# A change to a kernel

A Trainium2 kernel in raw Bass. Each change is traced through the code before it is run; then its result is given, and at the end why.

## The inputs

From the reference program:

~~~python
D_MODEL = 1024
BATCH = 1
SEQ = 512
DEPTH = 1
DEC_BATCH = 8
DEC_SEQ = 4
PAST_LEN = 4096
PAGE_SIZE = 128
RET_HEADS = 4
RET_DK = 128
RET_DV = 128
GLA_HEADS = 4
GLA_DK = 64
GLA_DV = 128
GLA_GATE_RANK = 16
GLA_GATE_TAU = 16.0
D_FF = 2816
CONV_WIDTH = 3
CHUNK = 64
ROPE_BASE = 10000.0
EPS = 1e-6
SPLIT_SIZES = (RET_HEADS * RET_DK, RET_HEADS * RET_DK, RET_HEADS * RET_DV, RET_HEADS * RET_DV,
               GLA_HEADS * GLA_DK, GLA_HEADS * GLA_DK, GLA_HEADS * GLA_DV, GLA_HEADS * GLA_DV,
               GLA_GATE_RANK, D_MODEL, D_MODEL)
D_IN = (2 * RET_HEADS * RET_DK + 2 * RET_HEADS * RET_DV + 2 * GLA_HEADS * GLA_DK
        + 2 * GLA_HEADS * GLA_DV + GLA_GATE_RANK + 2 * D_MODEL)
kernel_name = 'hybrid_retention_gla_convffn_step'
_drawn_inputs = setup_inputs
def setup_inputs(seed: int = 0) -> dict:
    key = jax.random.key(seed)
    ks = jax.random.split(key, 24)
    f32 = jnp.float32
    def nrm(k, shape, scale):
        return jax.random.normal(k, shape, f32) * scale
    def gain(k, shape):
        return 1.0 + 0.02 * jax.random.normal(k, shape, f32)
    return {
        'x_prompt': nrm(ks[0], (BATCH, SEQ, D_MODEL), 1.0),
        'x_sample': nrm(ks[1], (DEC_BATCH, DEC_SEQ, D_MODEL), 1.0),
        'state_ret': nrm(ks[2], (DEPTH, DEC_BATCH, RET_HEADS, RET_DK, RET_DV), 0.3),
        'state_gla': nrm(ks[3], (DEPTH, DEC_BATCH, GLA_HEADS, GLA_DK, GLA_DV), 0.3),
        'cache_conv': nrm(ks[4], (DEPTH, DEC_BATCH, CONV_WIDTH - 1, D_FF), 1.0),
        'ln1': gain(ks[5], (DEPTH, D_MODEL)),
        'w_in': nrm(ks[6], (DEPTH, D_MODEL, D_IN), D_MODEL ** -0.5),
        'w_gate_up': nrm(ks[7], (DEPTH, GLA_GATE_RANK, GLA_HEADS * GLA_DK), GLA_GATE_RANK ** -0.5),
        'b_gate_up': nrm(ks[8], (DEPTH, GLA_HEADS * GLA_DK), 0.1),
        'g_ret': gain(ks[9], (DEPTH, RET_HEADS * RET_DV)),
        'g_gla': gain(ks[10], (DEPTH, GLA_HEADS * GLA_DV)),
        'w_ret_out': nrm(ks[11], (DEPTH, RET_HEADS * RET_DV, D_MODEL), (RET_HEADS * RET_DV) ** -0.5),
        'w_gla_out': nrm(ks[12], (DEPTH, GLA_HEADS * GLA_DV, D_MODEL), (GLA_HEADS * GLA_DV) ** -0.5),
        'w_o': nrm(ks[13], (DEPTH, D_MODEL, D_MODEL), D_MODEL ** -0.5),
        'ln2': gain(ks[14], (DEPTH, D_MODEL)),
        'w_up': nrm(ks[15], (DEPTH, D_MODEL, 2 * D_FF), D_MODEL ** -0.5),
        'conv_w': nrm(ks[16], (DEPTH, CONV_WIDTH, D_FF), CONV_WIDTH ** -0.5),
        'conv_b': nrm(ks[17], (DEPTH, D_FF), 0.02),
        'w_down': nrm(ks[18], (DEPTH, D_FF, D_MODEL), D_FF ** -0.5),
        'ln_f': gain(ks[19], (D_MODEL,)),
    }
def setup_inputs(seed=0):
    import zlib
    import numpy as np
    out = dict(_drawn_inputs(seed))
    spreads = {}
    factors = {'g_ret': 8.0, 'g_gla': 8.0, 'ln2': 2.74, 'conv_b': 5.473, 'ln_f': 2.84}
    for name, (base, spread) in spreads.items():
        noise = np.random.default_rng([zlib.crc32(name.encode()), seed]).standard_normal(out[name].shape)
        drawn = base * np.exp(spread * noise) if base else spread * noise
        out[name] = __import__('jax').numpy.asarray(drawn.astype(out[name].dtype))
    for name, factor in factors.items():
        out[name] = (out[name] * factor).astype(out[name].dtype)
    return out
~~~

## The kernel

This version passes the check below. Parts that the changes do not touch are left out, as marked.

~~~python
from contextlib import ExitStack
import numpy as np
import concourse.bass as bass
from concourse import mybir
F32 = mybir.dt.float32
F32R = mybir.dt.float32r
U32 = mybir.dt.uint32
ALU = mybir.AluOpType
ACT = mybir.ActivationFunctionType
P = 128
D_MODEL, SEQ, DEC_BATCH, DEC_SEQ, PAST_LEN = 1024, 512, 8, 4, 4096
HEADS, RET_DK, DV, GLA_DK, RANK = 4, 128, 128, 64, 16
D_FF, CONV_WIDTH, CHUNK, EPS = 2816, 3, 64, 1e-6
NS = DEC_BATCH * DEC_SEQ
NT = SEQ + NS
HALF = NT // 2
NJ = SEQ // P
NC = SEQ // CHUNK
KD = D_MODEL // P
# ... lines 20 to 25 left out
HEAD_UNITS = [("gq", GQ), ("gk", GK), ("ga", GA), ("gv", GV), ("gv", GV + UC), ("rq", RQ), ("rq", RQ + UC),
              ("rk", RK), ("rk", RK + UC), ("rv", RV), ("rv", RV + UC), ("gg", GG), ("gg", GG + UC),
# ... lines 28 to 30 left out
U_UP = U_WO + 4
U_DOWN = U_UP + KF
U_END = U_DOWN + 12
# ... lines 34 to 40 stand in the diff
    c1[:, C1_ID:C1_ID + P] = np.eye(P)
    c1[:, C1_ONE:C1_ONE + P] = 1.0
    c1[:, C1_EPS] = EPS
    c2 = np.zeros((P, C2_N), np.float64)
    gamma = 1.0 - 2.0 ** (-5.0 - np.arange(HEADS))
    scale = RET_DK ** -0.5
    s = np.arange(NS)
# ... lines 48 to 62 stand in the diff
    half = RET_DK // 2
    inv = (10000.0 ** (-(np.arange(half, dtype=f) / f(half)).astype(np.float64))).astype(f)
    pos = np.concatenate([np.arange(SEQ), PAST_LEN + s % DEC_SEQ]).astype(f)
# ... lines 66 to 73 stand in the diff
    def did(self, ins):
        ins.then_inc(self.sem, 1)
        self.n += 1
    def wait(self):
        self.eng.wait_ge(self.sem, self.off + self.n)
def aux_uses():
    names = ["ln1", ("x", NJ)] + [("x", j) for j in range(NJ)]
# ... lines 81 to 87 stand in the diff
        (4, 0): [("v", 1)], (4, 1): [("b", 0), ("v", 2), ("ex", 0)],
        (5, 0): [("v", 3)], (5, 1): [("kt", 0), ("gs", 0), ("rope", 0)],
        (6, 0): [("gu", 0), ("gt", 0), ("rope", 1)], (6, 1): [("go", 0), ("gx", 0), ("gw", 0), ("rope", 2)],
# ... lines 91 to 108 stand in the diff
    for u in range(U_GATE):
        for j in ((1,) if HEAD_UNITS[u][0] == "ga" else (0, 1)):
            order.append(("mt", u, j))
            if (u, j) == (1, 1):
                order.append(("rstd1",))
# ... lines 114 to 122 left out
def build(nc, A, O):
# ... lines 124 to 127 left out
    T = NT * 4
    def at(name, shape, off, dt=F32):
        return nc.alloc_sbuf_tensor_at(name, shape, dt, offset=base + off)
# ... lines 131 to 148 left out
    R = o + T
    qk = at("qk", [P, 2 * HEADS, NT], R)
    gqk = at("gqk", [P, 4, NT], R + 8 * T)
    sq8 = at("sq8", [P, KD, NT], R)
    vg_o = R + 12 * T
    VB = (NJ + 1) * HEADS * DV * 4
# ... lines 155 to 157 left out
    vr = at("vr", [P, NJ, HEADS * DV], vr_o)
    vrs = at("vrs", [NS, HEADS * DV], vr_o + NJ * 2048)
    C = vr_o + VB
# ... lines 161 to 164 left out
    cache = at("cache", [2 * DEC_BATCH, D_FF], C + (NJ + 1) * D_MODEL * 4)
# ... lines 166 to 168 left out
    gst = at("gst", [P, 2, NC, DV], g)
    az = at("az", [P, NJ, 256], g)
    azs = at("azs", [NS, 256], g + 4096); g += 8192
    s0g = at("s0g", [P, DEC_BATCH, DV], g); g += 4096
    ktn = at("ktn", [P, NJ, P], g); g += 2048
    kts = at("kts", [NS, P], g); g += 512
    gvm = at("gvm", [3 * NS, DEC_BATCH, DV], g, F32R); g += 4096
# ... lines 176 to 184 stand in the diff
    wg = at("wg", [32, 256], o + T)
    swp, rsn = at("swp", [P, NT], o + T + 1024), at("rsn", [P, NT], o + 2 * T + 1024)
    o += 8192
    sqt, acc = at("sqt", [P, NT], o), at("acc", [P, NT], o + T)
    vrow = at("vrow", [NV, P], o + 2 * T)
    lnrow = at("lnrow", [KD, P], C + 16 * T)
    ln1 = at("ln1", [P, KD], C + 16 * T + 512)
# ... lines 192 to 199 stand in the diff
    gsq, grs = at("gsq", [P, NT], o), at("grs", [P, NT], o + T)
    hsq = [sqt, gsq]
    o += 2 * T
    c2 = at("c2", [P, C2_N], o)
    o = (o + C2_N * 4 + 31) // 32 * 32
# ... lines 205 to 207 left out
    gv3 = at("gv3", [3 * NS, DV], o_sc + 2 * T, F32R)
    END = o + (KF * 18 * 4 + 31) // 32 * 32 + P * 4 + 2 * NS * 4
    assert base + END <= nc.sbuf_usable_end, (base + END, nc.sbuf_usable_end)
    rkn = at("rkn", [P, NJ, P], vg_o)
    rks = at("rks", [NS, P], vg_o + 2048)
    rvm = at("rvm", [3 * NS, DEC_BATCH, DV], vg_o + 2560, F32R)
    rv3 = at("rv3", [3 * NS, DV], vg_o + 7424, F32R)
    assert 7424 + DV * 4 <= VB
# ... lines 216 to 221 stand in the diff
    assert R + 2 * KD * T <= vr_o
    ghi = at("ghi", [P, KF, NT], R, F32R)
    glo = at("glo", [P, KF, NT], R + KF * T, F32R)
# ... lines 225 to 227 left out
    seqs = ext[:, 2 + SEQ:EXT].rearrange("p (b t) -> p b t", t=DEC_SEQ + 2)
    conv_seqs = cb[:, 2 + SEQ:EXT].rearrange("p (b t) -> p b t", t=DEC_SEQ + 2)[:, :, 0:DEC_SEQ]
    gl = [at(f"gl{i}", [P, NT], f + 4544 + i * T) for i in range(2)]
    assert f + 4544 + 2 * T <= o
# ... lines 232 to 239 left out
    def vec(i):
        return vecs[:, i:i + 1]
    mm = ctx.enter_context(nc.psum_tensor("mm", [P, 4, 512], F32))
    ax = ctx.enter_context(nc.psum_tensor("ax", [P, 4, 512], F32))
# ... lines 244 to 247 left out
    def bank(name, b):
        return ax[:, 2 * (USE[name] % 2) + b, :]
# ... lines 250 to 252 left out
    def sem(name):
        return ctx.enter_context(nc.semaphore(name))
# ... lines 255 to 281 left out
    osq_done, o_ready = sem("osq_done"), sem("o_ready")
    swapped, qk_ready = sem("swapped"), sem("qk_ready")
    dec_in = [sem(f"dec_in{i}") for i in range(2)]
# ... lines 285 to 290 stand in the diff
    cb_first, conv_done, gelu_done, gl_scaled, g_hi, g_lo = map(
        sem, ("cb_first", "conv_done", "gelu_done", "gl_scaled", "g_hi", "g_lo"))
    fin_ready, conv_out, y_done, y_done_a, y_out, y_out_a = map(
        sem, ("fin_ready", "conv_out", "y_done", "y_done_a", "y_out", "y_out_a"))
    block = ctx.enter_context(nc.Block())
    HALVES = (slice(0, HALF), slice(HALF, NT))
    PAIR = (slice(0, GLA_DK), slice(GLA_DK, P))
# ... lines 298 to 304 left out
    def aux_wait_filled(eng, name):
        k = USE[name]
        eng.wait_ge(aux_filled[k % 2], k // 2 + 1)
    def aux_wait_drained(eng, name):
        k = USE[name]
        eng.wait_ge(aux_drained[k % 2], k // 2 + 1)
    def aux_take(eng, name):
        k = USE[name]
        if k >= 2:
            eng.wait_ge(aux_drained[k % 2], k // 2)
    def filled_sem(name):
        return aux_filled[USE[name] % 2]
    def drained_sem(name):
        return aux_drained[USE[name] % 2]
# ... lines 319 to 327 left out
    def vdst(h):
        big, small = (vg, vgs) if h < HEADS else (vr, vrs)
# ... lines 330 to 332 left out
    def _(sp):
        sp.dma_start(c1[:, :], A["c1"]).then_inc(c1_in, 16)
        sp.dma_start(x_smp[:, :], A["x_sample"].rearrange("b t d -> (b t) d")).then_inc(x_in[NJ], 16)
# ... lines 336 to 382 left out
        aux_wait_drained(sp, ("tail", 2))
# ... lines 384 to 394 left out
    def _(pool):
        st = Steps(pool, pool_step)
        def spread(out, v3, v, h, ready, last_ready):
# ... lines 398 to 400 left out
            st.wait()
            st.did(pool.tensor_copy(v3[2 * NS:3 * NS, :], x))
            st.wait()
            st.did(pool.tensor_tensor(v3[NS:2 * NS, :], x, v3[0:NS, :].bitcast(F32), ALU.subtract))
            st.wait()
            pool.tensor_tensor(out[:, :, :], v3[:, :].bitcast(F32).unsqueeze(1).to_broadcast([3 * NS, DEC_BATCH, DV]),
                               c2[0:3 * NS, C2_BM:C2_BM + DEC_BATCH].unsqueeze(2).to_broadcast([3 * NS, DEC_BATCH, DV]),
                               ALU.mult).then_inc(ready, 1)
        def key_low(step, keys, n, spread_ready):
            pool.wait_ge(k3_high, n)
            pool.wait_ge(*spread_ready)
            aux_wait_drained(pool, step)
# ... lines 413 to 418 stand in the diff
        pool.dma_start(vrow[V_LNF:V_LNF + KD, :], A["ln_f"].rearrange("(r p) -> r p", p=P)).then_inc(vec_in, 16)
        pool.dma_start(vrow[V_CW:V_CW + 3 * KF, :], A["conv_w"][0].rearrange("i (r p) -> (i r) p", p=P)).then_inc(vec_in, 16)
# ... lines 421 to 423 left out
        pool.dma_start(cache[:, :], A["cache_conv"][0].rearrange("b r d -> (b r) d")).then_inc(cache_in, 16)
        pool.dma_start(c2[:, :], A["c2"]).then_inc(c2_in, 16)
        pool.dma_start(cosT[:, :], A["rope"][:, 0, :]).then_inc(rope_in, 16)
        pool.dma_start(sinT[:, :], A["rope"][:, 1, :]).then_inc(rope_in, 16)
        pool.dma_start(wg[0:RANK, :], A["w_gate_up"][0]).then_inc(wg_in, 16)
        pool.dma_start(wg[RANK:RANK + 1, :], A["b_gate_up"]).then_inc(wg_in, 16)
# ... lines 430 to 432 left out
        for s in ORDER:
            if s[0] == "ex":
                p = s[1]
                if p == 0:
                    aux_wait_drained(pool, ("x", NJ - 1))
# ... lines 438 to 444 stand in the diff
                    pool.wait_ge(c2_in, 16)
                    aux_wait_drained(pool, ("v", 0))
                    spread(gvm, gv3, vgs, 0, gvm_ready, (masks_clear, 5))
            elif s[0] == "kt":
                key_low(s, kts, s[1] + 1, (gvm_ready, 2 * s[1] + 1))
            elif s[0] == "gu":
                aux_wait_drained(pool, s)
# ... lines 452 to 454 left out
            elif s[0] == "gw":
                h = s[1]
                if h + 1 < HEADS:
                    aux_wait_filled(pool, s)
                    aux_wait_drained(pool, ("v", h + 1))
                    spread(gvm, gv3, vgs, h + 1, gvm_ready, (gvm_ready, h + 1))
                if h % 2 == 1:
                    aux_wait_drained(pool, s)
                    pool.dma_start(O[5][0, :, h - 1:h + 1].rearrange("b r c v -> (r c) b v"), s0g[:, :, :]
# ... lines 464 to 471 stand in the diff
                for h in range(2):
# ... lines 473 to 478 stand in the diff
            elif s[0] == "rw":
                h = s[1]
                if h + 1 < HEADS:
                    aux_wait_filled(pool, s)
                    aux_wait_drained(pool, ("v", HEADS + h + 1))
                    spread(rvm, rv3, vrs, h + 1, rvm_ready, (rvm_ready, h + 1))
                aux_wait_drained(pool, s)
# ... lines 486 to 493 stand in the diff
            elif s[0] == "rp":
                aux_wait_drained(pool, s)
                pool.dma_start(O[2][0, 0, s[1]], rst[:, :]).then_inc(rst_out, 16)
        with pool.Fori(0, KF // 2) as i:
            for j in range(2):
                t = i * 2 + j
                pool.wait_ge(conv_done, t + 1)
                pool.tensor_copy(seqs[:, :, 0:2].unsqueeze(1), pt[:, bass.ds(t, 1), 2:18].rearrange(
# ... lines 502 to 504 left out
                pool.tensor_copy(pt[:, bass.ds(t, 1), 0:2], ext[:, SEQ:SEQ + 2].unsqueeze(1)).then_inc(pool_step, 1)
                pool.tensor_copy(pt[:, bass.ds(t, 1), 2:18].rearrange("p o (b t) -> p o b t", t=2),
                                 seqs[:, :, DEC_SEQ:DEC_SEQ + 2].unsqueeze(1)).then_inc(ext_saved, 1)
            for j in range(2):
                pool.wait_ge(gelu_done, i * 2 + j + 1)
                pool.tensor_tensor(gl[j][:, :], gl[j][:, :], rstd[:, :], ALU.mult).then_inc(gl_scaled, 1)
        pool.wait_ge(gst_out, 32)
        pool.wait_ge(s0g_out, 32)
        pool.wait_ge(s0r_out[0], 32)
        pool.wait_ge(s0r_out[1], 32)
        pool.wait_ge(rst_out, 64)
    @block.scalar
    def _(act):
        st = Steps(act, act_step)
        def run(out, in_, func, done, **kw):
            return act.activation(out, in_, func, **kw).then_inc(done, 1)
# ... lines 521 to 525 left out
        act.dma_start(lnrow[:, :], A["ln1"][0].rearrange("(r p) -> r p", p=P)).then_inc(ln1_in, 16)
        aux_wait_filled(act, "ln1")
        run(ln1[:, :], bank("ln1", 0)[:, 0:KD], ACT.Copy, drained_sem("ln1"))
# ... lines 529 to 535 left out
        def root(name, width):
            aux_wait_filled(act, name)
            run(halves(rstd[:, :]), bank2(name), ACT.Sqrt, drained_sem(name), scale=1.0 / width, bias=eps)
        norms = 0
        for s in ORDER:
# ... lines 541 to 544 left out
            elif k == "n1":
                aux_wait_drained(act, "ln1")
                aux_wait_drained(act, ("x", NJ))
# ... lines 548 to 559 left out
                run(vecs[:, :], bank("vec", 0)[:, 0:NV], ACT.Copy, drained_sem("vec"))
# ... lines 561 to 563 left out
                    drained_sem("cache"))
# ... lines 565 to 572 left out
            elif k == "v":
                aux_wait_filled(act, s)
                big, small = vdst(s[1])
# ... lines 576 to 589 left out
            elif k == "ex":
# ... lines 591 to 593 left out
                run(bcum[:, SEQ:NT], bank(("b", p), 1)[:, 0:NS], ACT.Copy, drained_sem(("b", p)))
                if p == 1:
                    aux_wait_drained(act, ("gw", 1))
                    aux_wait_filled(act, ("gt", 0))
                aux_wait_drained(act, ("b", p))
# ... lines 599 to 602 left out
            elif k == "kt":
                p = s[1]
                aux_wait_filled(act, s)
                if p == 1:
                    aux_wait_filled(act, ("gw", 1))
# ... lines 608 to 610 left out
                run(kts[:, :], bank(s, 1)[0:NS, 0:P], ACT.Copy, drained_sem(s))
            elif k == "go":
# ... lines 613 to 615 left out
                run(gla_out(2 * p + 1)[:, 0:SEQ], bank(s, 1), ACT.Copy, drained_sem(s))
            elif k == "gx":
# ... lines 618 to 620 left out
                run(gla_out(2 * s[1] + 1)[:, SEQ:NT], bank(s, 0)[:, NS:2 * NS], ACT.Copy, drained_sem(s))
            elif k in ("gsq", "rsq"):
                aux_wait_drained(act, ("go", s[1] // 2) if k == "gsq" else ("ro", s[1]))
                if k == "gsq":
                    aux_wait_drained(act, ("gx", s[1] // 2))
# ... lines 626 to 631 left out
            elif k in ("gn", "rn"):
# ... lines 633 to 635 left out
                run(halves(grs[:, :]), bank2(s), ACT.Sqrt, drained_sem(s), scale=1.0 / DV, bias=eps)
                norms += 1
            elif k == "rope":
# ... lines 639 to 643 left out
                st.did(act.activation(swp[0:half, :], qk[half:P, i, :], ACT.Copy))
                run(swp[half:P, :], qk[0:half, i, :], ACT.Copy, swapped)
            elif k == "ro":
# ... lines 647 to 657 stand in the diff
                act.wait_ge(drained[j], fills(j, u))
                run(y_parts(n)[0][:, :], y_parts(n)[0][:, :], ACT.Silu, silu_done)
            elif k == "y2":
# ... lines 661 to 665 left out
                run(yhi[:, y_parts(n)[1], :], y_parts(n)[0][:, :], ACT.Copy, y_hi)
        with act.Fori(0, 2) as it:
            for n in range(6):
                q, kind = n // 3, n % 3
                u = U_GATE + n
                done = F0[1] + 4 * q + (1, 2, 4)[kind]
# ... lines 672 to 720 left out
                    ACT.Copy, drained_sem(("tail", i)))
# ... lines 722 to 755 left out
        def last_rows(e):
# ... lines 757 to 764 left out
            ins = act.activation(out, bank(name, 0).rearrange("p (f j c) -> p f j c", f=2, j=2), ACT.Copy)
# ... lines 766 to 784 left out
    def _(dve):
        st = Steps(dve, dve_step)
# ... lines 787 to 810 left out
        for s in ORDER:
# ... lines 812 to 876 left out
                dve.tensor_scalar(las[:, :], bank(("zs",), 0)[0:NS, 0:256], 0.0, None, ALU.min
                                  ).then_inc(drained_sem(("zs",)), 1)
# ... lines 879 to 883 left out
            elif k == "ex":
# ... lines 885 to 888 left out
                for a, b, c in ((0, SEQ, CHUNK), (SEQ, NT, DEC_SEQ)):
                    v = bcum[:, a:b].rearrange("p (n c) -> p n c", c=c)
                    w = etl[:, a:b].rearrange("p (n c) -> p n c", c=c)
                    ins = dve.tensor_tensor(w, v[:, :, c - 1:c].to_broadcast([P, (b - a) // c, c]), v, ALU.subtract)
# ... lines 893 to 919 left out
            elif k == "gt":
                aux_wait_filled(dve, s)
                if s[1] == 1:
                    aux_wait_filled(dve, ("gx", 0))
                causal = c2[0:NS, C2_U4:C2_U4 + NS].bitcast(U32)
                st.did(dve.copy_predicated(gss[0][:, :], causal, bank(s, 0)[0:NS, 0:NS]))
                dve.copy_predicated(gss[1][:, :], causal, bank(s, 1)[0:NS, 0:NS]).then_inc(drained_sem(s), 1)
            elif k == "gu":
                p = s[1]
                aux_wait_filled(dve, s)
                for c in range(NC):
# ... lines 931 to 934 left out
                    st.wait()
                    last = CHUNK * (c + 1) - 1
                    ins = dve.scalar_tensor_tensor(gst[:, p, c, :], gst[:, p, c - 1, :], ebp[:, last:last + 1], new,
# ... lines 938 to 940 left out
                    else:
                        ins.then_inc(drained_sem(s), 1)
            elif k == "gw":
# ... lines 944 to 948 left out
                st.wait()
                b = 2 * (USE[s] % 2)
                dve.tensor_tensor(s0g[r, :, :].rearrange("p (a b) v -> p a (b v)", a=2), ax[r, b:b + 2, :],
                                  s0g[r, :, :].rearrange("p (a b) v -> p a (b v)", a=2), ALU.add
                                  ).then_inc(drained_sem(s), 1)
            elif k in ("gi", "ri"):
# ... lines 955 to 957 left out
                st.wait()
                h = s[1]
                norms += 1
                dve.scalar_tensor_tensor(normed(s), normed(s), vec((V_GGLA if k == "gi" else V_GRET) + h), grs[:, :],
                                         op0=ALU.mult, op1=ALU.mult).then_inc(o_ready, 1)
            elif k == "rope":
# ... lines 964 to 968 left out
                st.did(dve.tensor_tensor(rsn[:, :], swp[:, :], sinT[:, :], ALU.mult))
                st.did(dve.tensor_tensor(qk[:, i, :], qk[:, i, :], cosT[:, :], ALU.mult))
                st.wait()
                dve.tensor_tensor(qk[:, i, :], qk[:, i, :], rsn[:, :], ALU.add).then_inc(qk_ready, 1)
            elif k == "rk":
# ... lines 974 to 1007 stand in the diff
                t, _, norm = y_parts(n)
                dve.wait_ge(silu_done, n + 1)
                dve.wait_ge(o_ready, NORMS.index(norm) + 1)
                dve.tensor_tensor(t[:, :], t[:, :], normed(norm), ALU.mult).then_inc(y_prod, 1)
            elif k == "y2":
# ... lines 1013 to 1016 left out
        dve.wait_ge(rst_out, 16 * HEADS)
        with dve.Fori(0, 2) as it:
            for n in range(6):
                q, kind = n // 3, n % 3
                u = U_GATE + n
                for j in range(2):
# ... lines 1023 to 1037 left out
                    dve.tensor_tensor(mx[0][:, :], mx[0][:, :], mx[1][:, :], ALU.add).then_inc(m_sum, 1)
# ... lines 1039 to 1043 left out
        for n in range(4):
            u = U_WO + n
            for j in range(2):
                f = 2 * n + j
                dve.wait_ge(filled[j], FW[j] + n + 1)
                dve.tensor_tensor(halves(resid[:, f, :]), slot(j), halves(resid[:, f, :]), ALU.add).then_inc(drained[j], 1)
                dve.wait_ge(n_hi, KD + f + 1)
                dve.wait_ge(drained[j], FW[j] + n + 1)
                dve.scalar_tensor_tensor(nlo[:, f, :], resid[:, f, :], vec(V_LN2 + f), nhi[:, f, :].bitcast(F32),
                                         op0=ALU.mult, op1=ALU.subtract).then_inc(n_lo, 1)
                add_square(acc, hsq, f == 0)
            lo(u + 2, u % 2, u + 3)
        inverse(rstd[:, :], "rstd2", rstd_ready)
        dve.memset(ext[:, 0:2], 0.0).then_inc(conv_done, 1)
        dve.wait_ge(rstd_ready, 2)
        with dve.Fori(0, KF // 2) as i:
            st.off = i * 6
            for j in range(2):
                t = i * 2 + j
                dve.wait_ge(conv_done, t + 1)
                dve.wait_ge(ext_prev, t + 1)
                dve.wait_ge(filled[j], i * 2 + FU[j] + 1)
                st.did(dve.tensor_tensor(ext[:, 2:2 + HALF], mm[:, 2 * j, 0:HALF], rstd[:, 0:HALF], ALU.mult))
                st.did(dve.tensor_tensor(ext[:, 2 + HALF:2 + SEQ], mm[:, 2 * j + 1, 0:SEQ - HALF], rstd[:, HALF:SEQ],
                                         ALU.mult))
                dve.tensor_tensor(seqs[:, :, 2:2 + DEC_SEQ],
                                  mm[:, 2 * j + 1, SEQ - HALF:HALF].rearrange("p (b t) -> p b t", t=DEC_SEQ),
                                  rstd[:, SEQ:NT].rearrange("p (b t) -> p b t", t=DEC_SEQ), ALU.mult
# ... lines 1072 to 1076 left out
                st.wait()
                dve.scalar_tensor_tensor(cb[:, 0:CONV], ext[:, 2:2 + CONV], vecs[:, bass.ds(t + (V_CW + 2 * KF), 1)],
                                         cb[:, 0:CONV], op0=ALU.mult, op1=ALU.add).then_inc(conv_done, 1)
            u = U_UP
            lo(u + 2, u % 2, i * 2 + (u + 3))
            for j in range(2):
# ... lines 1083 to 1085 left out
                dve.tensor_tensor(halves(gl[j][:, :]), slot(j), halves(gl[j][:, :]), ALU.mult).then_inc(drained[j], 1)
# ... lines 1087 to 1094 left out
        st.off, st.n = 0, st.n + 6 * (KF // 2 - 1)
# ... lines 1096 to 1116 left out
        def factors(e):
            dve.wait_ge(last_roots, 1 if e == 0 else 3)
            ins = dve.reciprocal(rstd_col[:, 2 * e:2 * e + 2], rstd_col[:, 2 * e:2 * e + 2])
# ... lines 1120 to 1141 left out
    def _(pe):
        def product(j, s, jj, ks, xh, xl, first=True, last=True, ready=None, banks=(0, 1)):
            for n, (kw, kx) in enumerate(ks):
# ... lines 1145 to 1148 left out
                for m, (w, x) in enumerate(((wh, xh), (wh, xl), (wl, xh))):
                    for a in banks:
                        ins = pe.matmul(mm[:, 2 * j + a, 0:HALF], w, x[:, kx, HALF * a:HALF * (a + 1)],
# ... lines 1152 to 1154 left out
        def small(out, w, x, start=True, stop=True, done=None):
            ins = pe.matmul(out, w, x, start=start, stop=stop, skip_group_check=True)
            if done is not None:
                ins.then_inc(done, 1)
        def turn(out, in_, done=None):
            ins = pe.transpose(out, in_, ident[0:in_.shape[0], 0:in_.shape[0]])
# ... lines 1161 to 1167 left out
        def summed(name, sq):
            aux_take(pe, name)
            for a in range(2):
                small(bank(name, a)[:, 0:HALF], ones, sq[:, HALF * a:HALF * (a + 1)],
                      done=filled_sem(name) if a else None)
# ... lines 1173 to 1192 left out
        def first_unit(c):
            for k in (2 * c, 2 * c + 1):
# ... lines 1195 to 1197 left out
                for j in range(2):
                    ins = product(j, 0, j, [(k, k)], nhi, nlo, first=k == 0, last=k == KD - 1)
# ... lines 1200 to 1206 left out
        for s in ORDER:
# ... lines 1208 to 1220 left out
                turn(bank("vec", 0)[:, 0:NV], vrow[:, :], filled_sem("vec"))
# ... lines 1222 to 1226 left out
                         filled_sem("cache") if t == KF - 1 else None)
# ... lines 1228 to 1270 left out
            elif k == "gu":
# ... lines 1272 to 1276 left out
                for h in (2 * p, 2 * p + 1):
                    o = slice(GLA_DK * (h % 2), GLA_DK * (h % 2) + GLA_DK)
                    for c in range(NC):
                        t = slice(CHUNK * (c % 2), CHUNK * (c % 2) + CHUNK)
                        small(bank(s, c % 2)[o, DV * (c // 2):DV * (c // 2 + 1)], ktn[t, c // 2, o],
                              vg[t, c // 2, DV * h:DV * (h + 1)],
                              done=filled_sem(s) if h % 2 and c == NC - 1 else None)
            elif k == "go":
                p = s[1]
                aux_wait_drained(pe, ("gs", p))
                aux_wait_drained(pe, ("gu", p))
# ... lines 1288 to 1293 left out
                for c in range(1, NC):
                    t = slice(CHUNK * c, CHUNK * (c + 1))
                    for i, r in enumerate(PAIR):
                        small(bank(s, i)[:, t], gst[r, p, c - 1, :], gqk[r, p, t], start=False, stop=True,
                              done=filled_sem(s) if i and c == NC - 1 else None)
            elif k == "gx":
                p = s[1]
                aux_wait_drained(pe, ("gt", p))
# ... lines 1302 to 1309 left out
                for b in range(DEC_BATCH):
                    t = slice(DEC_SEQ * b, DEC_SEQ * (b + 1))
                    small(out[:, :, t], s0g[:, b, :], qbs[:, :, t], start=False, stop=b == DEC_BATCH - 1,
                          done=filled_sem(s) if b == DEC_BATCH - 1 else None)
            elif k in ("gw", "rw"):
# ... lines 1315 to 1323 left out
                aux_take(pe, s)
                for a in range(2):
                    small(bank(s, a), k3[:, :], vm[:, 4 * a:4 * (a + 1), :].rearrange("s b v -> s (b v)"),
                          done=filled_sem(s) if a else None)
            elif k in ("gn", "rn"):
                pe.wait_ge(osq_done, NORMS.index(s) + 1)
                summed(s, gsq)
# ... lines 1331 to 1371 stand in the diff
                u = U_GATE + n
                pe.wait_ge(lo_ready, it * 6 + (u + 1))
                for j in range(2):
# ... lines 1375 to 1411 left out
        for q in range(4):
            for part in range(3):
# ... lines 1414 to 1418 left out
                for j in range(2):
# ... lines 1420 to 1422 left out
                    ins = product(j, u % 2, j, ks, ghi, glo, first=part == 0, last=part == 2, ready=ready)
# ... lines 1424 to 1441 left out
        def last_sum(e):
            pe.wait_ge(drained[0], FD[0] + 4 + e)
            pe.wait_ge(last_acc, e + 1)
            for n, sq in enumerate((facc, osq[1])):
                if n == 1:
                    pe.wait_ge(last_sq, 2 * e + 2)
                for j in (2 * e, 2 * e + 1):
                    done = last_sums if e == 0 and n == 1 and j == 1 else None
                    small(mm[:, e, j:j + 1], sq[:, P * j:P * (j + 1)], ones[:, 0:1], start=n == 0 and j == 2 * e,
                          stop=n == 1, done=done)
                if e == 1:
                    small(mm[0:NS, e, NJ:NJ + 1], sq[:, SEQ:NT], ones[:, 0:1], start=False, stop=n == 1,
                          done=last_sums if n == 1 else None)
# ... lines 1455 to 1492 left out
~~~

## The check

Each version is built for the chip and then run in the instruction-level simulator with its race detector on. The run must end, and the outputs must be finite and agree with the reference within bounds. A version can fail by a data race, a semaphore race, a deadlock, NaN or inf, wrong values, a read of memory that it has not written, or a refusal by the build. The simulator fills memory that was never written with NaN and refuses most reads of bytes that still belong to an earlier tile. The race detector takes semaphore waits and drains, with what follows from them, as order. Queue order serves between TensorE's matmuls and transposes, except in the row-tile case below; on another engine it does not order a compute instruction's write after an earlier compute instruction's read, whatever the distance. It also counts as data races, when nothing orders them, two engines on one PSUM bank and 32-partition quadrant, reads included; two matmuls from different row tiles of one tiling mode into one bank and quadrant; and two Pool instructions in which different Q7 cores both read or both write the same 16 partitions, the cores being counted from each operand's start partition. A wait on an engine's compute instruction covers its earlier compute instructions. Most reads of SBUF or PSUM bytes last written under another tensor's name are refused, padding included.

## Change 1, to the kernel above

~~~diff
--- before.py
+++ after.py
@@ -34,7 +34,7 @@
 V_LN1, V_LN2, V_LNF, V_GRET, V_GGLA, V_CW, V_CB = 0, 8, 16, 24, 28, 32, 32 + 3 * KF
 NV = V_CB + KF
 C1_ID, C1_ONE, C1_EPS, C1_N = 0, 128, 256, 264
-C2_DS, C2_QD, C2_TL, C2_TLS, C2_BM, C2_U, C2_U4, C2_N = 0, 128, 256, 272, 276, 284, 412, 444
+C2_DS, C2_QD, C2_TL, C2_TLS, C2_BM, C2_U, C2_U4, C2_N = 0, 128, 256, 260, 264, 272, 400, 432
 def constants():
     f = np.float32
     c1 = np.zeros((P, C1_N), f)
@@ -48,15 +48,15 @@
     same = (s[:, None] // DEC_SEQ == s[None, :] // DEC_SEQ) & (s[:, None] <= s[None, :])
     j = np.arange(P)
     chunk = (j[:, None] // CHUNK == j[None, :] // CHUNK) & (j[:, None] <= j[None, :])
-    decay = np.zeros((P, HEADS, SEQ))
+    decay = np.zeros((P, HEADS, 2, P))
     for h in range(HEADS):
         c2[:NS, C2_DS + NS * h:C2_DS + NS * (h + 1)] = same * gamma[h] ** (s[None, :] - s[:, None]) * scale
         c2[:, C2_QD + NS * h:C2_QD + NS * (h + 1)] = gamma[h] ** (s % DEC_SEQ + 1)
-        for t in range(NJ):
-            c2[:, C2_TL + HEADS * t + h] = gamma[h] ** (SEQ - 1 - P * t - j) * scale
+        c2[:, C2_TL + h] = gamma[h] ** (P - 1 - j) * scale
         c2[:NS, C2_TLS + h] = gamma[h] ** (DEC_SEQ - 1 - s % DEC_SEQ) * scale
-        gap = np.arange(SEQ)[None, :] - j[:, None]
-        decay[:, h] = np.where(gap >= 0, gamma[h] ** np.maximum(gap, 0) * scale, 0.0)
+        gap = j[None, :] - j[:, None]
+        decay[:, h, 0] = np.where(gap >= 0, gamma[h] ** np.maximum(gap, 0) * scale, 0.0)
+        decay[:, h, 1] = gamma[h] ** (j + 1)[None, :]
     c2[:3 * NS, C2_BM:C2_BM + DEC_BATCH] = np.tile(s[:, None] // DEC_SEQ == np.arange(DEC_BATCH)[None, :], (3, 1))
     c2[:, C2_U:C2_U + P] = chunk / 16.0
     c2[:NS, C2_U4:C2_U4 + NS] = same / 16.0
@@ -66,8 +66,8 @@
     ang = (inv[:, None] * pos[None, :]).astype(f).astype(np.float64)
     rope = np.stack([np.concatenate([np.cos(ang), np.cos(ang)]), np.concatenate([-np.sin(ang), np.sin(ang)])], 1)
     return c1, c2.astype(f), decay.astype(f), rope.astype(f)
-def gamma4(h):
-    return float((1.0 - 2.0 ** (-5.0 - h)) ** DEC_SEQ)
+def gamma(h, n):
+    return float((1.0 - 2.0 ** (-5.0 - h)) ** n)
 class Steps:
     def __init__(self, eng, sem):
         self.eng, self.sem, self.n, self.off = eng, sem, 0, 0
@@ -81,7 +81,7 @@
     names += [s[0] if len(s) == 1 and s[0] in ("rstd1", "vec", "cache") else s for s in middle_order() if s[0] in PSUM_STEPS]
     names += ["rstd2"] + [("tail", i) for i in range(3)] + [("y", m) for m in range(KD - 2)] + [("ye", 0), ("ye", 1)]
     return {n: k for k, n in enumerate(names)}
-PSUM_STEPS = ("rstd1", "vec", "cache", "v", "z", "zs", "b", "kt", "gs", "gt", "gu", "gx", "go", "gw", "gn", "rk", "rs0", "rs1", "ro", "rw", "rp", "rn")
+PSUM_STEPS = ("rstd1", "vec", "cache", "v", "z", "zs", "b", "kt", "gs", "gt", "gu", "gx", "go", "gw", "gn", "rk", "rs", "ro", "rw", "rp", "rn")
 def middle_order():
     after = {
         (1, 0): [("vec",)], (1, 1): [("cache",)], (2, 1): [("sc",)], (3, 0): [("z",), ("zs",), ("la",)], (3, 1): [("v", 0)],
@@ -91,18 +91,18 @@
         (7, 0): [("gw", 1), ("b", 1), ("rope", 3)], (7, 1): [("ex", 1), ("rope", 4)],
         (8, 0): [("kt", 1), ("gs", 1), ("rope", 5)], (8, 1): [("gu", 1), ("gt", 1), ("rope", 6)],
         (9, 0): [("go", 1), ("gx", 1), ("gw", 2), ("rope", 7)], (9, 1): [("gw", 3), ("v", 4), ("gsq", 0)],
-        (10, 0): [("rk", 0), ("rs0", 0), ("gn", 0), ("gsq", 1), ("v", 5), ("gi", 0)],
-        (10, 1): [("rs1", 0), ("gn", 1), ("gsq", 2), ("v", 6), ("gi", 1)],
+        (10, 0): [("rk", 0), ("gn", 0), ("gsq", 1), ("v", 5), ("gi", 0)],
+        (10, 1): [("rs", 0), ("rp", 0), ("gn", 1), ("gsq", 2), ("v", 6), ("gi", 1)],
         (11, 0): [("ro", 0), ("rw", 0), ("v", 7)],
-        (11, 1): [("gn", 2), ("gsq", 3), ("rp", 0), ("rk", 1), ("gi", 2)],
-        (12, 0): [("gn", 3), ("rs0", 1), ("rs1", 1), ("rsq", 0), ("gi", 3)],
-        (12, 1): [("ro", 1), ("rw", 1), ("rn", 0), ("rsq", 1), ("rp", 1), ("rk", 2), ("ri", 0),
+        (11, 1): [("gn", 2), ("gsq", 3), ("rk", 1), ("gi", 2)],
+        (12, 0): [("gn", 3), ("rs", 1), ("rp", 1), ("rsq", 0), ("gi", 3)],
+        (12, 1): [("ro", 1), ("rw", 1), ("rn", 0), ("rsq", 1), ("rk", 2), ("ri", 0),
                   ("sl", 0), ("sl", 1), ("sl", 2), ("y1", 0), ("y1", 1)],
-        (13, 0): [("rs0", 2), ("rs1", 2), ("rn", 1), ("ri", 1), ("y1", 2), ("y2", 0), ("y2", 1)],
-        (13, 1): [("ro", 2), ("rw", 2), ("rsq", 2), ("rp", 2), ("rk", 3), ("sl", 3), ("sl", 4), ("sl", 5), ("y1", 3),
+        (13, 0): [("rs", 2), ("rp", 2), ("rn", 1), ("ri", 1), ("y1", 2), ("y2", 0), ("y2", 1)],
+        (13, 1): [("ro", 2), ("rw", 2), ("rsq", 2), ("rk", 3), ("sl", 3), ("sl", 4), ("sl", 5), ("y1", 3),
                   ("y2", 2)],
-        (14, 0): [("rs0", 3), ("rs1", 3), ("rn", 2), ("ri", 2), ("y2", 3), ("y1", 4), ("y1", 5), ("y2", 4)],
-        (14, 1): [("ro", 3), ("rw", 3), ("rsq", 3), ("rp", 3), ("rn", 3), ("sl", 6), ("sl", 7), ("ri", 3), ("y2", 5),
+        (14, 0): [("rs", 3), ("rp", 3), ("rn", 2), ("ri", 2), ("y2", 3), ("y1", 4), ("y1", 5), ("y2", 4)],
+        (14, 1): [("ro", 3), ("rw", 3), ("rsq", 3), ("rn", 3), ("sl", 6), ("sl", 7), ("ri", 3), ("y2", 5),
                   ("y1", 6), ("y2", 6), ("y1", 7), ("y2", 7)],
     }
     order = [("n1",), ("split", 1)]
@@ -176,9 +176,9 @@
     bcum, ebp, ebm, etl = (at(n, [P, NT], g + i * T) for i, n in enumerate(("bcum", "ebp", "ebm", "etl")))
     g += 4 * T
     o = C + 16 * T
-    assert g + SEQ * 4 <= o
+    assert g + 4 * P * 4 <= o
     vst = [at(f"vst{i}", [P, NT], o + i * T) for i in range(2)]
-    dec = [at(f"dec{i}", [P, SEQ], (g, o)[i]) for i in range(2)]
+    dec = [at(f"dec{i}", [P, 2, 2, P], (g, o)[i]) for i in range(2)]
     o += 2 * T
     s0r = [at(f"s0r{i}", [P, DEC_BATCH, DV], o + i * 4096) for i in range(2)]
     ga = at("ga", [32, NT], o)
@@ -192,8 +192,8 @@
     o_sc = o
     gsc = [at(f"gsc{i}", [P, NJ, P], o + i * T) for i in range(2)]
     gss = [at(f"gss{i}", [NS, NS], o + i * T + 2048) for i in range(2)]
-    rsc = at("rsc", [P, 1280], o)
-    RS0 = [0, 512, 896, 1152]
+    rsc = at("rsc", [P, NJ, P], o)
+    rsp = at("rsp", [P, NJ - 1, DV], o + NJ * P * 4)
     mx = [at(f"mx{i}", [P, NT], o + i * T) for i in range(2)]
     o += 5120
     cosT, sinT = at("cosT", [P, NT], o), at("sinT", [P, NT], o + T)
@@ -216,6 +216,8 @@
     rqs = at("rqs", [P, NS], vg_o + 6656)
     rss = at("rss", [NS, NS], vg_o + 6784)
     rst = at("rst", [P, DV], vg_o + 6912)
+    rqd = at("rqd", [P, NJ - 1, P], vg_o + 7936)
+    assert 7936 + (NJ - 1) * P * 4 <= VB
     mhi = at("mhi", [P, KD, NT], R, F32R)
     mlo = at("mlo", [P, KD, NT], R + KD * T, F32R)
     gsig = at("gsig", [P, 4, NT], vr_o)
@@ -285,6 +287,7 @@
     s0r_in = [sem(f"s0r_in{i}") for i in range(2)]
     s0r_out = [sem(f"s0r_out{i}") for i in range(2)]
     rst_out = sem("rst_out")
+    rqd_ready = sem("rqd_ready")
     silu_done, y_prod, y_hi, y_lo = map(sem, ("silu_done", "y_prod", "y_hi", "y_lo"))
     gate_done, m_sum, m_hi, m_lo = map(sem, ("gate_done", "m_sum", "m_hi", "m_lo"))
     ext_prev, ext_saved = sem("ext_prev"), sem("ext_saved")
@@ -413,6 +416,11 @@
             pool.tensor_tensor(k3[2 * NS:3 * NS, :], keys[:, :], k3[0:NS, :].bitcast(F32), ALU.subtract
                                ).then_inc(k3_ready, 1)
             pool.wait_ge(k3_ready, n)
+        def decayed_queries(h):
+            pool.wait_ge(dec_in[h // 2], 16)
+            pool.tensor_tensor(rqd[:, :, :], qk[:, h, P:SEQ].rearrange("p (j c) -> p j c", c=P),
+                               dec[h // 2][:, h % 2, 1:2, :].to_broadcast([P, NJ - 1, P]), ALU.mult).then_inc(rqd_ready, 1)
+            pool.wait_ge(rqd_ready, h + 1)
         for off, name, n in ((V_LN1, "ln1", KD), (V_LN2, "ln2", KD), (V_GRET, "g_ret", HEADS), (V_GGLA, "g_gla", HEADS),
                              (V_CB, "conv_b", KF)):
             pool.dma_start(vrow[off:off + n, :], A[name][0].rearrange("(r p) -> r p", p=P)).then_inc(vec_in, 16)
@@ -438,7 +446,7 @@
                     aux_wait_drained(pool, "cache")
                 else:
                     pool.wait_ge(s0g_out, 16)
-                    pool.dma_start(dec[0][:, :], A["decay"][:, 0, :]).then_inc(dec_in[0], 16)
+                    pool.dma_start(dec[0][:, :, :, :], A["decay"][:, 0:2]).then_inc(dec_in[0], 16)
                 pool.dma_start(s0g[:, :, :], A["state_gla"][0, :, 2 * p:2 * p + 2].rearrange("b r c v -> (r c) b v")
                                ).then_inc(s0g_in, 16)
                 if p == 0:
@@ -464,8 +472,10 @@
                                    ).then_inc(s0g_out, 16)
             elif s == ("v", 7):
                 aux_wait_filled(pool, s)
-                pool.dma_start(dec[1][:, :], A["decay"][:, 1, :]).then_inc(dec_in[1], 16)
+                pool.dma_start(dec[1][:, :, :, :], A["decay"][:, 2:4]).then_inc(dec_in[1], 16)
             elif s[0] == "rk" and s[1] > 0:
+                aux_wait_filled(pool, ("ro", s[1] - 1))
+                decayed_queries(s[1])
                 key_low(s, rks, 2 + s[1] + 1, (rvm_ready, s[1] + 1))
             elif s == ("rk", 0):
                 pool.wait_ge(qk_ready, 8)
@@ -473,6 +483,7 @@
                     pool.dma_start(s0r[h][:, :, :], A["state_ret"][0, :, h].rearrange("b c v -> c b v")
                                    ).then_inc(s0r_in[h], 16)
                 aux_wait_filled(pool, ("gw", 3))
+                decayed_queries(0)
                 key_low(s, rks, 3, (gvm_ready, HEADS))
                 aux_wait_drained(pool, ("v", 4))
                 spread(rvm, rv3, vrs, 0, rvm_ready, (gvm_ready, HEADS))
@@ -486,8 +497,6 @@
                 pool.dma_start(O[3][0, :, h].rearrange("b c v -> c b v"), s0r[h % 2][:, :, :]
                                ).then_inc(s0r_out[h % 2], 16)
                 if h + 2 < HEADS:
-                    aux_wait_drained(pool, ("rs1", h))
-                    pool.dma_start(dec[h % 2][:, :], A["decay"][:, h + 2, :]).then_inc(dec_in[h % 2], 16)
                     pool.wait_ge(s0r_out[h % 2], 16)
                     pool.dma_start(s0r[h % 2][:, :, :], A["state_ret"][0, :, h + 2].rearrange("b c v -> c b v")
                                    ).then_inc(s0r_in[h % 2], 16)
@@ -647,11 +656,6 @@
                 aux_wait_filled(act, s)
                 st.did(act.activation(qk[:, s[1], 0:SEQ], bank(s, 0), ACT.Copy))
                 run(qk[:, s[1], SEQ:NT], bank(s, 1)[:, 0:NS], ACT.Copy, drained_sem(s))
-            elif k == "rp":
-                aux_wait_filled(act, s)
-                if s[1] > 0:
-                    act.wait_ge(rst_out, 16 * s[1])
-                run(rst[:, :], bank(s, 0)[:, 0:DV], ACT.Copy, drained_sem(s))
             elif k == "sl":
                 n = s[1]
                 u, j = 11 + n // 2, n % 2
@@ -974,34 +978,43 @@
                 h = s[1]
                 aux_wait_filled(dve, s)
                 aux_wait_filled(dve, ("rp", h - 1) if h else ("gw", 3))
-                tail = c2[:, C2_TL + h:C2_TL + 4 * NJ:HEADS].unsqueeze(2).to_broadcast([P, NJ, P])
-                st.did(dve.tensor_tensor(rkn[:, :, :], bank(s, 0).rearrange("p (j c) -> p j c", j=NJ), tail, ALU.mult))
+                st.did(dve.tensor_scalar(rkn[:, :, :], bank(s, 0).rearrange("p (j c) -> p j c", j=NJ),
+                                         c2[:, C2_TL + h:C2_TL + h + 1], None, ALU.mult))
                 tail = c2[0:NS, C2_TLS + h:C2_TLS + h + 1]
                 st.did(dve.tensor_scalar(k3[0:NS, :], bank(s, 1)[0:NS, 0:P], tail, None, ALU.mult))
                 dve.tensor_scalar(k3[NS:2 * NS, :], bank(s, 1)[0:NS, 0:P], tail, None, ALU.mult).then_inc(k3_high, 1)
                 dve.tensor_scalar(rks[:, :], bank(s, 1)[0:NS, 0:P], tail, None, ALU.mult).then_inc(drained_sem(s), 1)
-            elif k == "rs0":
+            elif k == "rs":
                 h = s[1]
-                dve.wait_ge(dec_in[h % 2], 16 * (h // 2 + 1))
+                st.did(dve.tensor_tensor(rqs[:, :], qk[:, h, SEQ:NT], c2[:, C2_QD + NS * h:C2_QD + NS * (h + 1)], ALU.mult))
+                dve.wait_ge(dec_in[h // 2], 16)
                 aux_wait_filled(dve, s)
                 aux_wait_filled(dve, ("ro", h - 1) if h else ("go", 1))
-                st.did(dve.tensor_tensor(rsc[:, 0:SEQ], bank(s, 0), dec[h % 2][:, :], ALU.mult))
-                dve.tensor_tensor(rsc[:, RS0[1]:RS0[2]], bank(s, 1)[:, 0:SEQ - P], dec[h % 2][:, 0:SEQ - P], ALU.mult
-                                  ).then_inc(drained_sem(s), 1)
-            elif k == "rs1":
-                h = s[1]
-                st.did(dve.tensor_tensor(rqs[:, :], qk[:, h, SEQ:NT], c2[:, C2_QD + NS * h:C2_QD + NS * (h + 1)], ALU.mult))
-                aux_wait_filled(dve, s)
-                st.did(dve.tensor_tensor(rsc[:, RS0[2]:RS0[3]], bank(s, 0)[:, 0:2 * P], dec[h % 2][:, 0:2 * P], ALU.mult))
-                st.did(dve.tensor_tensor(rsc[:, RS0[3]:], bank(s, 0)[:, 2 * P:3 * P], dec[h % 2][:, 0:P], ALU.mult))
+                st.did(dve.tensor_tensor(rsc[:, :, :], bank(s, 0).rearrange("p (j i) -> p j i", j=NJ),
+                                         dec[h // 2][:, h % 2, 0:1, :].to_broadcast([P, NJ, P]), ALU.mult))
                 dve.tensor_tensor(rss[:, :], bank(s, 1)[0:NS, 0:NS], c2[0:NS, C2_DS + NS * h:C2_DS + NS * (h + 1)],
                                   ALU.mult).then_inc(drained_sem(s), 1)
+            elif k == "rp":
+                h = s[1]
+                aux_wait_filled(dve, s)
+                aux_wait_filled(dve, ("ro", h - 1) if h else ("gx", 1))
+                st.did(dve.tensor_copy(rsp[:, 0, :], bank(s, 0)[:, 0:DV]))
+                for j in range(1, NJ):
+                    st.wait()
+                    if j == NJ - 1 and h > 0:
+                        dve.wait_ge(rst_out, 16 * h)
+                    ins = dve.scalar_tensor_tensor(rsp[:, j, :] if j < NJ - 1 else rst[:, :], rsp[:, j - 1, :], gamma(h, P),
+                                                   bank(s, 0)[:, DV * j:DV * (j + 1)], op0=ALU.mult, op1=ALU.add)
+                    if j < NJ - 1:
+                        st.did(ins)
+                    else:
+                        ins.then_inc(drained_sem(s), 1)
             elif k == "rw":
                 h = s[1]
                 aux_wait_filled(dve, s)
                 b = 2 * (USE[s] % 2)
                 t = s0r[h % 2][:, :, :].rearrange("p (a b) v -> p a (b v)", a=2)
-                dve.scalar_tensor_tensor(t, t, gamma4(h), ax[:, b:b + 2, :], op0=ALU.mult, op1=ALU.add
+                dve.scalar_tensor_tensor(t, t, gamma(h, DEC_SEQ), ax[:, b:b + 2, :], op0=ALU.mult, op1=ALU.add
                                          ).then_inc(drained_sem(s), 1)
             elif k == "y1":
                 n = s[1]
@@ -1331,41 +1344,38 @@
             elif k == "rk":
                 pe.wait_ge(qk_ready, 8)
                 turn_tokens(s, qk[:, HEADS + s[1], :])
-            elif k == "rs0":
+            elif k == "rs":
                 h = s[1]
                 aux_take(pe, s)
-                for j in range(2):
-                    small(bank(s, j)[:, 0:SEQ - P * j], qk[:, HEADS + h, P * j:P * (j + 1)], qk[:, h, P * j:SEQ],
-                          done=filled_sem(s) if j else None)
-            elif k == "rs1":
+                for j in range(NJ):
+                    c = slice(P * j, P * (j + 1))
+                    small(bank(s, 0)[:, c], qk[:, HEADS + h, c], qk[:, h, c])
+                small(bank(s, 1)[0:NS, 0:NS], qk[:, HEADS + h, SEQ:NT], qk[:, h, SEQ:NT], done=filled_sem(s))
+            elif k == "rp":
                 h = s[1]
+                aux_wait_drained(pe, ("rk", h))
+                aux_wait_drained(pe, ("v", HEADS + h))
                 aux_take(pe, s)
-                for j in (2, 3):
-                    small(bank(s, 0)[:, 2 * P * (j - 2):2 * P * (j - 2) + SEQ - P * j],
-                          qk[:, HEADS + h, P * j:P * (j + 1)], qk[:, h, P * j:SEQ])
-                small(bank(s, 1)[0:NS, 0:NS], qk[:, HEADS + h, SEQ:NT], qk[:, h, SEQ:NT], done=filled_sem(s))
+                for j in range(NJ):
+                    small(bank(s, 0)[:, DV * j:DV * (j + 1)], rkn[:, j, :], vr[:, j, DV * h:DV * (h + 1)],
+                          done=filled_sem(s) if j == NJ - 1 else None)
             elif k == "ro":
                 h = s[1]
-                aux_wait_drained(pe, ("rs0", h))
-                aux_wait_drained(pe, ("rs1", h))
-                aux_wait_drained(pe, ("v", HEADS + h))
-                pe.wait_ge(s0r_in[h % 2], 16 * (h // 2 + 1))
+                aux_wait_drained(pe, ("rs", h))
                 aux_take(pe, s)
                 for j in range(NJ):
-                    small(bank(s, 0)[:, P * j:SEQ], vr[:, j, DV * h:DV * (h + 1)], rsc[:, RS0[j]:RS0[j] + SEQ - P * j],
-                          start=j == 0, stop=j == NJ - 1)
+                    small(bank(s, 0)[:, P * j:P * (j + 1)], vr[:, j, DV * h:DV * (h + 1)], rsc[:, j, :], start=j == 0,
+                          stop=j == 0)
+                pe.wait_ge(s0r_in[h % 2], 16 * (h // 2 + 1))
                 small(bank(s, 1)[:, 0:NS], vrs[:, DV * h:DV * (h + 1)], rss[:, :], stop=False)
                 for b in range(DEC_BATCH):
                     t = slice(DEC_SEQ * b, DEC_SEQ * (b + 1))
-                    small(bank(s, 1)[:, t], s0r[h % 2][:, b, :], rqs[:, t], start=False, stop=b == DEC_BATCH - 1,
-                          done=filled_sem(s) if b == DEC_BATCH - 1 else None)
-            elif k == "rp":
-                h = s[1]
-                aux_wait_drained(pe, ("rk", h))
-                aux_take(pe, s)
-                for j in range(NJ):
-                    small(bank(s, 0)[:, 0:DV], rkn[:, j, :], vr[:, j, DV * h:DV * (h + 1)], start=j == 0,
-                          stop=j == NJ - 1, done=filled_sem(s) if j == NJ - 1 else None)
+                    small(bank(s, 1)[:, t], s0r[h % 2][:, b, :], rqs[:, t], start=False, stop=b == DEC_BATCH - 1)
+                aux_wait_drained(pe, ("rp", h))
+                pe.wait_ge(rqd_ready, h + 1)
+                for j in range(1, NJ):
+                    small(bank(s, 0)[:, P * j:P * (j + 1)], rsp[:, j - 1, :], rqd[:, j - 1, :], start=False,
+                          done=filled_sem(s) if j == NJ - 1 else None)
         with pe.Fori(0, 2) as it:
             for n in range(6):
                 q, kind = n // 3, n % 3
~~~

### Trace

1. Hunks in order.
- `C2_*`: the tail table shrinks from 16 to 4 columns; C2_N goes 444 to 432.
- `constants`: `decay` becomes [128, 4, 2, 128]; the tail is local to a 128-token tile.
- `gamma(h, n)` replaces `gamma4`.
- PSUM steps: `rs` replaces `rs0`/`rs1`; `rp` now precedes `ro`.
- `dec`: [P,2,2,P], two heads per buffer.
- `rsc` is 2048 bytes; new `rsp` at o_sc+2048; new `rqd` at vg_o+7936; new `rqd_ready`.
- Pool: `decayed_queries`, two whole `dec` loads, refills removed.
- ACT: the `rp` branch is gone.
- DVE: `rk` tail scalar, merged `rs`, recurrence in `rp`.
- PE: `rs`, `rp`, `ro` rewritten.

2. c2 columns: TL 256..260, TLS 260..264, BM 264..272, U 272..400, U4 400..432. No overlap; 432*4 = 1728, a multiple of 32, so later buffers move down. `dec` is 2*2*128*4 = 2048 bytes, the same as SEQ*4, below T = 2176. No growth.

3. Bytes in the vg area: rvm 2560..6656, rqs to 6784, rss to 6912, rst to 7424, rv3 to 7936, rqd to 9472; VB = 5*4*128*4 = 10240. In the score area: rsc 0..2048, rsp 2048..3584, gv3 from 4352. No two live retention buffers meet.

4. Arithmetic. The tile product is P_j = sum k*gamma^(127-i)*scale*v. The recurrence `rsp[:, j-1]*gamma(h,P) + bank` gives S_j. A query at i sees the previous state through gamma^(i+1), which is `decay[:, h, 1]`. The diagonal has gap = query minus key, with rows as keys, matching `small(bank, k, q)`. `rsp` is [dk, dv] and `rqd` [dk, tokens], so `ro` receives [dv, tokens]. S_3 goes to `rst`, the final state. Formulae and orientations agree with a causal retention.

5. PSUM bits in `ro`, bank 0: j=0 has start=True and clears the whole bank's bits; j=1..3 with start=False land on clear bits and overwrite. The later `rsp` products add there. The Trainium skill, on PSUM, gives this as a working idiom for disjoint columns. Bank 1 starts with the `vrs` product (default start) and then adds b=0..7. In `rs` and `rp`, four starts share a bank, but no column is accumulated later, so clearing bits loses nothing.

6. Is `rqd` at h=0 written over live vg/vgs bytes? It covers vg's last 256 bytes and vgs heads 0, 1 and part of 2. PE reads them in gu, go and gx, all before gw 3; Pool does `aux_wait_filled(pool, ("gw", 3))` before `decayed_queries(0)`. Pool's own spread reads need completion too: gw 3 needs the gvm of head 3, whose spread itself waits on `(gvm_ready, h + 1)`, and that covers heads 1 and 2. The PE wait in gw is in left-out lines, but Pool's explicit gvm_ready waits cover the reads of heads 0 to 2.

7. `rqd` for h=1..3: `aux_wait_filled(pool, ("ro", s[1] - 1))`, and ro's only fill increment is now on its last matmul, j=3, which reads rqd[:, 2]. That closes the write after read. PE waits `rqd_ready` h+1. Pool reads qk[:, h, 128:512]; ACT overwrites it after ro h is filled, which is behind that PE wait. qk_ready 8 was waited at rk 0.

8. Pool neighbours: the new op starts at partition 0 in every operand. Before it lies at most spread's final multiply, also starting at 0; after it `pool.wait_ge(rqd_ready, h + 1)` stands before key_low's shifted partitions. The core mapping does not cross.

9. DVE `rqs` is now written before the `ro h-1` wait. Could PE still read rqs in ro h-1? The earlier DVE step rk h waited for PE's rk fill. PE order: ro 0 (11,0) then rk 1 (11,1); ro 1 then rk 2 within (12,1); ro 2 then rk 3 within (13,1). That fill covers the earlier matmuls. For h=0, DVE waited gw 3 in rk 0, which covers vg's readers. The qk read after DVE's rope write is covered by PE's `qk_ready` 8 wait before rk.

10. `rsc` waits ro h-1, or go 1. `rsp` lies over gss[0] and gsc[1]: `aux_wait_filled(dve, ("ro", h - 1) if h else ("gx", 1))`, with gx 1 behind go 1. Each recurrence link has `st.did` then `st.wait`. The operands are one SBUF and one PSUM tensor, within the one-PSUM-input rule the Trainium skill states for VectorE.

11. `rst`: before j=3, DVE waits `rst_out` 16, 32, 48 for h=1..3; Pool issues DMA h only after rp h drained, so increments cannot mix. At h=0 it covers vg bytes whose readers ended by gx 1 and gw 3.

12. Removed waits. ro's v wait moved to rp h, which precedes ro h on PE. `rs` drained covers rqs, rsc and rss. `rp` drained covers rsp. The `rs1` wait on Pool guarded a refill that is gone. `dec[0]` serves h=0,1 after the ex 1 load; `dec[1]` serves h=2,3 after v 7. Both DVE and Pool wait 16 on the right semaphore.

13. Slots: each `rs`, `rp`, `ro` has one fill and one drain. Around head 0: rs0, rp0, gn1, v6, ro0, so ro0 takes gn1's slot after its ACT drain. Cycle? DVE rp0 needs PE rp0, which needs rk 0 and v 4 drained; both earlier. Pool has spread rvm 0 before it blocks at rp 0, so rw 0 is fed. Head 1: rqd 1 needs ro 0; rp1 needs rst_out 16 from Pool's rp 0. Head 3: Pool rk 3 (13,1) precedes rp 3 (14,0) and ro 3 (14,1). No cycle found.

14. Later overlays: PE ro 3 waits for rqd_ready 4 and rp 3 drained, so gate units filled afterwards cover all reads of rsc, rsp and rqd before mx or mlo. The placement of yhi and the y parts, and the declaration of `A["decay"]`, are in left-out lines and cannot be decided.

15. Weighing: no printed line yields a race, cycle or wrong term. The riskiest access is `rqd` written over vg/vgs, closed by the `("gw", 3)` wait; next is the early `rqs` write, closed by the rk fill behind ro h-1. The forecast is that the version passes.

Verdict before the run: it passes the check (chance of passing: 86 in 100).

### Result

The version failed with a data race.

~~~text
RaceCondition: Single-core race (core 0)
WRITE(glo_134) without proper synchronization with prior op READ(s0r1_95) that updates s0r_out1 to 32, but this WRITE only waited on s0r_out1 >= 16. The prior op is SDMA packets on SWDGE queue 0 (qPoolDynamic) engines 0,1,2,3,4,5,6,7,8,9,10,11,12,13,14,15 (#32 on engine 0).
Prior Instruction I-649 :  PL DMACopy wait:S[aux_drained1]>=32 out=[dt.float32@out_3_set+49152:[[128, 128], [65536, 8], [1, 128]]] in=[dt.float32@s0r1_95_set:[[1024, 128], [128, 8], [1, 128]]] queue=qPoolDynamic mode=Copy oob_is_err=True cce_op=AluOpType.bypass single_packet=False ant_dge_precooked=False  update:S[s0r_out1]+=16
Current Instruction I-2172 : DVE TensorTensor out=[dt.float32r@glo_134_set:R[DVE_tmp_2179][[11968, 128], [1, 544]]] in=[dt.float32@gl1_138_set:[[544, 128], [1, 544]], dt.float32@ghi_133_set:R[DVE_tmp_2177][[11968, 128], [1, 544]]] op=AluOpType.subtract  update:S[g_lo]++1
~~~

## Trying a fix

I-649 is Pool's store of `s0r[1]` for head 3 (`O[3]`), whose `s0r_out1` count reaches 32; I-2172 is DVE's write of `glo`, likely placed over those bytes, with only `s0r_out1 >= 16` behind it. Before the change, `rp 3` followed `rw 3`, so the `rst` store came later on the same rings. DVE's `dve.wait_ge(rst_out, 16 * HEADS)` therefore proved that the state store's reads were over. The new row `(14, 0): [("rs", 3), ("rp", 3), ...` puts the `rst` store first, and count 64 no longer says anything about I-649. Pool's closing waits order nothing on DVE. The repair is a DVE wait for `s0r_out[1]` at 32 beside the `rst_out` wait, where the old order was taken. Head 2's store of `s0r[0]` still precedes `rp 3`, so it stays covered.

~~~diff
--- before.py
+++ after.py
@@ -1029,4 +1029,5 @@
                 dve.tensor_tensor(ylo[:, y, :], t[:, :], yhi[:, y, :].bitcast(F32), ALU.subtract).then_inc(y_lo, 1)
         dve.wait_ge(rst_out, 16 * HEADS)
+        dve.wait_ge(s0r_out[1], 32)
         with dve.Fori(0, 2) as it:
             for n in range(6):
~~~

Heads 1 and 3 each add 16 to `s0r_out[1]`, and Pool waits for the first 16 before refilling, so 32 means the head 3 store is complete. That store needs only `rw 3` drained, which DVE does inside `ORDER`, before the new wait, so no cycle arises. Memory use is unchanged. The remaining risk is a later fault, in `ghi`, the convolution or the values, that the stopped run never reached. Chance of passing: 90 in 100.

The patched version passed the check.

The pass confirms that DVE lacked order behind head 3's state store; `s0r_out[1]` at 32 cures that (not run on a chip). The wait holds DVE's gate loop until that store is complete; a wait just before the loop that writes `glo` would likely do, but the left-out lines may place other tensors on these bytes. The try's "likely placed over those bytes" rests on `vr_o`, which is set in left-out lines; the race message shows that `glo` and `s0r[1]` do share bytes. The stopped run had already come to `ghi`, which I-2172 reads, and to the convolution, which stands earlier in the same DVE loop; only their later uses were left unreached.

## Why change 1 failed

Within one ring a later packet's write comes after an earlier packet's read, so the later store's increment covers the earlier store's reads on that ring. Only this protected the state buffer before the change. For the h=3 store of the failing version a chip has no order either, so it could store overwritten state, though much work stands between that store and the write of `glo` (not run).

The trace in hindsight. Step 14 stopped short at "gate units filled afterwards cover all reads of rsc, rsp and rqd before mx or mlo". It followed only the rewritten score buffers into the later overlays and did not ask who still reads `s0r` when `glo` arrives at `R + KF * T`. Step 12 listed removed waits but missed an order that vanished by moving a step.

Step 11 examined `rst_out` only for the reuse of `rst`. The printed `dve.wait_ge(rst_out, 16 * HEADS)` also guarded the reads of the stores queued before the last `rst` store. Listing Pool's stores in the new order, and searching the printed lines for waits on `s0r_out`, which stand on Pool alone, would have pointed to the gap, though a wait in left-out lines could not be ruled out.

Step 15's "no printed line yields a race, cycle or wrong term" was false: the printed step order, stores and waits take away the order that this reuse needed. For the later overlays the forecast of a pass rested on compute readers alone.

To carry over. When a change reorders steps that issue DMAs on one queue, list for each completion wait the earlier DMAs whose reads it covered only by that order, and check that every later reuse of their source bytes is still ordered behind those reads, for example by a wait on the DMA itself or on a later one on the same rings.
